# A change to a kernel

A Trainium2 kernel in raw Bass. Each change is traced through the code before it is run; then its result is given, and at the end why.

## The inputs

From the reference program:

~~~python
D_MODEL = 1024
BATCH = 1
SEQ = 512
DEPTH = 2
CHUNK = 64
HEAD_DIM = 64
NORM_EPS = 1e-6
D_RWKV = D_MODEL // 2
N_RWKV_HEADS = D_RWKV // HEAD_DIM
D_CONV = D_MODEL // 2
CONV_WIDTH = 31
LORA_DECAY = 64
LORA_ICLR = 64
LORA_GATE = 128
GN_EPS = 1e-5 * HEAD_DIM
CONV_LN_EPS = 1e-5
COLS_RWKV = 3 * D_RWKV + LORA_DECAY + LORA_ICLR + LORA_GATE
COLS_A = COLS_RWKV + 2 * D_CONV
N_FOX_HEADS = D_MODEL // HEAD_DIM
D_FOX = N_FOX_HEADS * HEAD_DIM
COLS_C = 4 * D_FOX + N_FOX_HEADS
Q_BLOCK = 128
D_FF = 2816
N_A_LAYERS = (DEPTH + 1) // 2
N_C_LAYERS = DEPTH // 2
GRID_W = 64
ROPE_THETA = 10000.0
EPS = 1e-6
MLA_HEADS = 6
MLA_NOPE = 64
MLA_ROPE = 32
MLA_V = 64
MLA_Q_RANK = 256
MLA_KV_RANK = 128
GQA_HEADS = 6
GQA_KV_HEADS = 2
GQA_DIM = 64
GMLP_GROUPS = 4
GMLP_DIM = 64
GMLP_CHUNK = 128
W_A = MLA_HEADS * MLA_V
W_B = GQA_HEADS * GQA_DIM
W_C = GMLP_GROUPS * GMLP_DIM
D_MIX = W_A + W_B + W_C
D_IN = 1568
MEM_TOKENS = 256
MEM_HEADS = 4
MEM_DIM = 128
CONV_W = 3
def setup_inputs(seed=0):
    out = dict(first_inputs(seed))
    for name, value in second_inputs(seed + 1).items():
        if name != "x":
            out[name + "_2"] = value
    return out
def setup_inputs(seed=0):
    import zlib
    import numpy as np
    out = dict(_drawn_inputs(seed))
    spreads = {}
    factors = {'a_lnx_g': 5.072,
     'c_q_norm_g': 7.198,
     'c_k_norm_g': 7.938,
     'mla_q_norm_2': 8.0,
     'gqa_q_norm_2': 8.0,
     'gqa_k_norm_2': 8.0,
     'gmlp_v_norm_2': 5.163,
     'gmlp_b_s_2': 5.412,
     'mem_x_norm_2': 8.0,
     'mem_kv_norm_2': 8.0,
     'ffn_conv_b_2': 8.0}
    for name, (base, spread) in spreads.items():
        noise = np.random.default_rng([zlib.crc32(name.encode()), seed]).standard_normal(out[name].shape)
        drawn = base * np.exp(spread * noise) if base else spread * noise
        out[name] = __import__('jax').numpy.asarray(drawn.astype(out[name].dtype))
    for name, factor in factors.items():
        out[name] = (out[name] * factor).astype(out[name].dtype)
    return out
~~~

## The kernel

This version passes the check below. Parts that the changes do not touch are left out, as marked.

~~~python
from contextlib import ExitStack
import numpy as np
import concourse.bass as bass
from concourse import mybir
ALU = mybir.AluOpType
ACT = mybir.ActivationFunctionType
AX = mybir.AxisListType
F32 = mybir.dt.float32
F32R = mybir.dt.float32r
P128 = 128
T = 512
TT = T // P128
# ... lines 13 to 15 left out
FT = FF // P128
# ... lines 17 to 55 left out
def build(nc, dram, out, phases, final=True):
    ctx = ExitStack()
    with ctx:
# ... lines 59 to 65 left out
        X = sb("X", [128, DT, T])
# ... lines 67 to 73 left out
        WK = sb("WK", [128, 38, T])
# ... lines 75 to 77 left out
        OMU = sb("OMU", [128, 18])
        CON = sb("CON", [128, NCON])
        ST = sb("ST", [128, 3, 64])
        AS = sb("AS", [128, 4, 8])
        NRM = sb("NRM", [128, 2, TT])
        PST = sb("PST", [128, 2, TT])
        PS = ctx.enter_context(nc.psum_tensor("PS", [128, 8, 512], F32))
# ... lines 85 to 88 left out
        def S(name):
            if name not in sems:
                sems[name] = ctx.enter_context(nc.semaphore(name))
            return sems[name]
# ... lines 93 to 97 left out
        ident, ones, blk = con("ident"), con("ones"), con("blk")
# ... lines 99 to 129 left out
        def panels(eng, where, body, start=0, count=None):
# ... lines 131 to 154 left out
        def split_hi(act, slot, half, m):
# ... lines 156 to 158 left out
            nc.scalar.activation(WHI[:, slot, :], RAW[:, slot, :], ACT.Copy).then_inc(S("w_hi"), 1)
        def split_lo(dve, slot, half, m):
            dve.wait_ge(S("w_hi"), m + 1)
            nc.vector.tensor_tensor(WLO[:, slot, :], RAW[:, slot, :], WHI[:, slot, :].bitcast(F32), ALU.subtract).then_inc(S("w_lo"), 1)
        def ahead(split, eng, p, s_):
            if isinstance(p.N, int) and p.N + s_ + 2 >= NT:
                return
            split(eng, p.nslot(s_), p.nhalf(s_) + 1, p.N + (s_ + 2))
# ... lines 167 to 169 left out
        def bank(slot, i=0):
            return PS[:, 4 * slot + i, :]
        def feature_hi(pe, p, s_, hi, ks, first, i=0, n=T, fresh=None):
# ... lines 173 to 187 left out
        def feature_piece(pe, p, s_, hi, lo, ks, first, last, i=0, n=T, fresh=None):
# ... lines 189 to 260 left out
        def token_piece(pe, p, s_, hi, lo, ks, cols, first, last, tiles=TT):
# ... lines 262 to 285 left out
        def norm_square(act, pos, k):
            wait_x(act, pos, k)
            if pos < len(plan):
                gain = input_gain(*plan[pos][:2])
                nc.scalar.activation(WK_R[:, XHI + k, :], X[:, k, :], ACT.Copy, scale=gain(k)).then_inc(S("norm_hi"), 1)
            nc.scalar.activation(SC[:, k, :], X[:, k, :], ACT.Square).then_inc(S("norm_squares"), 1)
# ... lines 292 to 320 left out
        def running(dve, name, at, squares, sq_at, d):
            if 0 < d < DT - 1:
                dve.wait_ge(S(squares), sq_at + d + 1)
                if d > 1:
                    dve.wait_ge(S(name), at + d - 1)
                nc.vector.tensor_tensor(SC[:, 0, :], SC[:, 0, :], SC[:, d, :], ALU.add).then_inc(S(name), 1)
        def early(pos):
            return pos > 0 and plan[pos - 1][0] in ("mixb", "mem", "ffnc")
        def late(pos):
            return pos < len(plan) and plan[pos][0] == "ffn" and not early(pos)
# ... lines 331 to 333 left out
        def norm_root(act, n, P0):
            act.wait_ge(S("norm_sum"), n + 1)
            nc.scalar.activation(NRM[:, 0, :], PS[:, 4 * (1 - P0 % 2) + 3, 0:T:128], ACT.Sqrt, bias=eps[:, 0:1], scale=1.0 / D).then_inc(S("norm_root"), 1)
# ... lines 337 to 342 left out
        def norm_act(act, pos, n, P0):
# ... lines 344 to 346 left out
            if not early(pos):
# ... lines 348 to 353 left out
        def norm_copy(act, n, P0):
            act.wait_ge(S("norm_spread"), n + 1)
            nc.scalar.activation(RS[:, 1, :], PS[:, 4 * (1 - P0 % 2) + 2, :], ACT.Copy).then_inc(S("norm_rs"), 1)
        early_before = [0]
        for pos in range(len(plan) + 1):
            early_before.append(early_before[-1] + early(pos))
        def norm_recip(dve, n):
            dve.wait_ge(S("norm_root"), n + 1)
            nc.vector.reciprocal(NRM[:, 1, :], NRM[:, 0, :]).then_inc(S("norm_recip"), 1)
        def norm_dve(dve, n, gain):
            for k in range(DT):
                dve.wait_ge(S("norm_hi"), DT * n + k + 1)
                nc.vector.scalar_tensor_tensor(out=H_LO[:, k, :], in0=X[:, k, :], scalar=gain(k), in1=WK_R[:, XHI + k, :].bitcast(F32),
# ... lines 367 to 386 left out
        def out_product(pe, kind, p, hi, lo, fresh, between=None):
# ... lines 388 to 411 left out
        def joint_pool(pool, pos):
# ... lines 413 to 418 left out
            else:
                pool.wait_ge(S("at_pv"), b["unit"] + 8 * TT)
# ... lines 421 to 446 left out
        def joint_act(act, pos):
            act.wait_ge(S("joint_done"), joints[pos] + 1)
            nc.scalar.activation(joint_kept, PS[:, joint_bank(pos), :], ACT.Copy).then_inc(S("joint_copied"), 1)
        def mem_pool(pool):
            pool.wait_ge(S("piece_done"), 2 * FT)
            pool.dma_start(mem_raw, dram["m_mem"]).then_inc(S("mem_loaded"), 16)
# ... lines 453 to 461 left out
        def mem_act(act, where, d):
            if d == 1:
                act.wait_ge(S("mem_loaded"), 16)
                nc.scalar.activation(mem_squares, mem_raw, ACT.Square).then_inc(S("mem_squares"), 1)
            if d == 4:
                act.wait_ge(S("mem_sum"), 1)
                nc.scalar.activation(mem_root, PS[:, mem_sum_bank(where), 0:MEM], ACT.Sqrt, bias=eps[:, 0:1], scale=1.0 / D).then_inc(S("mem_root"), 1)
        def mem_dve(dve, d):
# ... lines 470 to 475 left out
            if d == 5:
                dve.wait_ge(S("mem_root"), 1)
                nc.vector.reciprocal(mem_recip, mem_root).then_inc(S("mem_recip"), 1)
# ... lines 479 to 483 left out
        def post_pe(pe, kind, where, m, hi, lo, fresh):
# ... lines 485 to 500 left out
            else:
                for _ in range(3):
                    pe.matmul(PS[:, 4 * last.slot + 3, :], ident, con("reset"), start=True, stop=True)
# ... lines 504 to 507 left out
        def post_act(act, kind, where, m, pos, gain):
            n = len(out_pieces(kind))
            for d in range(DT):
# ... lines 511 to 517 left out
                if d < DT - 1:
                    nc.scalar.activation(F[:, d, :], bank(p.slot), ACT.Copy, scale=gain(d)).then_inc(S("panel_out"), 1)
# ... lines 520 to 523 left out
            nc.scalar.activation(PST[:, 0, :], PS[:, 4 * p.slot + 1, 0:T:128], ACT.Sqrt, bias=eps[:, 0:1], scale=1.0 / D).then_inc(S("post_root"), 1)
            nc.scalar.activation(F[:, DT - 1, :], bank(p.slot), ACT.Copy, scale=gain(DT - 1)).then_inc(S("panel_out"), 1)
        def post_dve(dve, kind, where, m):
            last = len(out_pieces(kind)) - 1
            for d in range(DT):
                p = out_panel(where, d)
                for s_ in range(last):
                    ahead(split_lo, dve, p, s_)
                running(dve, "post_running", (DT - 2) * m, "post_squares", DT * m, d - 1)
                if d < DT - 1:
                    ahead(split_lo, dve, p, last)
# ... lines 535 to 537 left out
            nc.vector.reciprocal(PST[:, 1, :], PST[:, 0, :]).then_inc(S("post_recip"), 1)
            ahead(split_lo, dve, p, last)
            dve.wait_ge(S("post_spread"), m + 1)
            def add(k):
                dve.wait_ge(S("post_scaled"), DT * m + k + 1)
                nc.vector.tensor_tensor(X[:, k, :], X[:, k, :], F[:, k, :], ALU.add).then_inc(S("x_post"), 1)
# ... lines 544 to 569 left out
        def res_dve(dve, kind, where, after):
            for d in range(DT):
                p, last = out_panel(where, d), len(out_pieces(kind)) - 1
                for s_ in range(last):
                    ahead(split_lo, dve, p, s_)
                out_done(dve, p, kind)
                nc.vector.tensor_tensor(X[:, d, :], X[:, d, :], bank(p.slot), ALU.add).then_inc(S("panel_out"), 1)
                if after:
                    running(dve, "norm_running", (DT - 2) * early_before[after[0]], "norm_squares", DT * after[1], d - 1)
                ahead(split_lo, dve, p, last)
        def parts_act(act, made, at, n, hi0):
            for k in range(n):
                made(act, k)
                nc.scalar.activation(WK_R[:, hi0 + k, :], H[:, k, :], ACT.Copy).then_inc(S("mix_hi"), 1)
        def parts_dve(dve, at, n, hi0):
            for k in range(n):
                dve.wait_ge(S("mix_hi"), at + k + 1)
# ... lines 587 to 594 left out
        def ffn_pe(pe, n, b):
            g = group(b, "ffn", 0)
            panels(pe, g, lambda p: first_tiles(pe, p, b["norm"], 2), 0, 1)
            if b["norm"] == 0:
                pe.wait_ge(S("const_loaded"), 16)
            if late(b["norm"]):
                second_tiles(pe, ffn_panel(b, 1), ffn_panel(b, 0), b["norm"])
                panels(pe, g, lambda p: two_tiles(pe, p), 2)
            else:
                panels(pe, g, lambda p: two_tiles(pe, p), 1)
        def ffn_act(act, n, b):
            apart = late(b["norm"])
            def one(p):
# ... lines 608 to 622 left out
                nc.scalar.activation(at_tile(WK_R, 8, p.e), at_tile(HID, 0, p.e), ACT.Copy).then_inc(S("hidden_hi"), 1)
            panels(act, group(b, "ffn", 0), one, 0, 2)
            panels(act, group(b, "ffn", 0), one, 2)
        def ffn_dve(dve, n, b):
            apart = late(b["norm"])
            def one(p):
                first, second = p.is_first(), isinstance(p.e, int) and p.e == 1
                gate, up = SC[:, p.slot, :], SC[:, 2 + p.slot, :]
                if not (apart and second):
                    ahead(split_lo, dve, p, 0)
                if apart and first:
                    norm_tree(dve, b["norm"])
                    ahead(split_lo, dve, p, 1)
                    norm_recip(dve, b["norm"])
                    ahead(split_lo, dve, ffn_panel(b, 1), 0)
# ... lines 638 to 641 left out
                if not (apart and first):
                    ahead(split_lo, dve, p, 1)
                dve.wait_ge(S("piece_done"), p.N + 2)
                nc.vector.tensor_tensor(up, bank(p.slot, 1), RS[:, 1, :], ALU.mult).then_inc(S("panel_out"), 1)
# ... lines 646 to 651 left out
            panels(dve, group(b, "ffn", 0), one, 0, 2)
            panels(dve, group(b, "ffn", 0), one, 2)
# ... lines 654 to 662 left out
        env = dict(nc=nc, S=S, X=X, H=H, HS=HS, SC=SC, HID=HID, WK=WK, WK_R=WK_R, SC_R=SC_R, H_LO=H_LO, HID_LO=HID_LO, XHI=XHI, RS=RS, VEC=VEC, VH=VH, OMU=OMU,
                   CON=CON, ST=ST, AS=AS, PS=PS, vec=vec, con=con, ident=ident, ones=ones, blk=blk, flat=flat,
                   panels=panels, load_pieces=load_pieces, pe_bank=pe_bank, bank=bank, eps=eps, dram=dram, group=group,
                   feature_piece=feature_piece, token_piece=token_piece, h_fresh=h_fresh, two_tiles=two_tiles,
                   first_tiles=first_tiles, first_tokens=first_tokens, norm_copy=norm_copy, NRM=NRM, RAW=RAW, WHI=WHI, WLO=WLO,
                   h_hi=h_hi, h_lo=h_lo, h_hi_t=h_hi_t, h_lo_t=h_lo_t, ahead=ahead, split_hi=split_hi, split_lo=split_lo,
# ... lines 669 to 679 left out
        def _(sp):
            sp.dma_start(VEC[:], dram["vec"]).then_inc(S("vec_loaded"), 16)
            for i in range(DT // 2):
                sp.dma_start(X[:, 2 * i:2 * i + 2, :], dram["x"][:, 2 * i:2 * i + 2, :]).then_inc(S(f"x_loaded{i}"), 16)
# ... lines 684 to 696 left out
            else:
# ... lines 698 to 700 left out
                sp.dma_start(out, X[:]).then_inc(S("stored"), 16)
# ... lines 702 to 735 left out
        def _(dve):
# ... lines 737 to 742 left out
            split_lo(dve, 0, 0, 0)
            split_lo(dve, 1, 0, 1)
# ... lines 745 to 763 left out
            if final:
                norm_recip(dve, NN)
                dve.wait_ge(S("norm_spread"), NN + 1)
                for k in range(DT):
                    nc.vector.scalar_tensor_tensor(out=H[:, k, :], in0=X[:, k, :], scalar=vec("fin", k), in1=PS[:, 4 * (1 - NP_ % 2) + 2, :],
                                                   op0=ALU.mult, op1=ALU.mult).then_inc(S("out_made"), 1)
        @block.tensor
        def _(pe):
            for pos, (kind, idx, n, b) in enumerate(plan):
# ... lines 773 to 783 left out
                fresh = "mix_hi", "mix_lo", b["mix"]
# ... lines 785 to 798 left out
    def __init__(self, P0, N0, e, P, N, half):
        self.P0, self.N0, self.e, self.P, self.N, self.half = P0, N0, e, P, N, half
        self.slot = P0 % 2
    def nslot(self, s):
        return (self.N0 + s) % 2
    def nhalf(self, s):
        return self.half + (self.N0 % 2 + s) // 2
    def is_first(self):
        return isinstance(self.e, int) and self.e == 0
class Steps:
    def __init__(self, eng, sem, at=0):
        self.eng, self.sem, self.n = eng, sem, at
    def sig(self, ins):
        ins.then_inc(self.sem, 1)
        self.n += 1
    def done(self, *instructions):
        for i in instructions:
            self.sig(i)
        self.eng.wait_ge(self.sem, self.n)
def memory_attention(env, spec):
    S, PS, AS, nc, ident = env["S"], env["PS"], env["AS"], env["nc"], env["ident"]
    heads, n = spec["heads"], spec["keys"]
    N = heads * TT
# ... lines 822 to 840 stand in the diff
            pe.wait_ge(S("at_copied"), U + 1)
            if t == 0 and h >= 2:
                pe.wait_ge(S("mix_lo"), at + h - 1)
            for b in range(n // 128):
# ... lines 845 to 894 stand in the diff
    N = pairs * TT
    def unit(u):
        return u // TT, u % TT, keys(u % TT)
    def stat(i, U, n=2, j=0):
        o = 2 * (U % 4) + j
        return AS[:, i, o:o + n]
    def score_banks(u):
        o = 2 * ((u + 1) % 2)
        return slice(o, o + 2)
    def pe(pe, U0, norm0, out0, free=None, beside=None, released=None):
        def scores(u):
            g, t, n = unit(u)
            U = U0 + u
            if u == 1 and free:
                pe.wait_ge(S("panel_out"), free)
            if u >= 2:
                pe.wait_ge(S("at_exp"), U - 1)
            products = spec["products"](g, t, n)
            for k, pair in enumerate(products):
                for i, (q, k_) in enumerate(pair):
                    mm = pe.matmul(PS[:, score_banks(u).start + i, 0:n], q, k_, start=(k == 0), stop=(k == len(products) - 1))
            mm.then_inc(S("at_scores"), 1)
        def turn(u):
            g, t, n = unit(u)
            U = U0 + u
            pe.wait_ge(S("at_norm"), norm0 + u + 1)
            if u >= 1:
                pe.wait_ge(S("at_copied"), U)
            for i in range(2):
                for b in range(n // 128):
                    mm = pe.transpose(PS[:, 4 + i, 128 * b:128 * b + 128], spec["P"](u % 4, i)[:, 128 * b:128 * b + 128], ident)
            mm.then_inc(S("at_turned"), 1)
        def pv(u):
            g, t, n = unit(u)
            U = U0 + u
            pe.wait_ge(S("at_copied"), U + 1)
            if t == 0 and g >= 2:
                pe.wait_ge(S("at_out"), out0 + TT * (g - 1))
            if t == 0 and released:
                released(g)
            for b in range(n // 128):
                for i in range(2):
                    mm = pe.matmul(PS[64 * i:64 * i + 64, 6 + g % 2, 128 * t:128 * t + 128], spec["v"](g, i, b),
                                   spec["PT"](u % 2, i)[:, 128 * b:128 * b + 128],
                                   start=(t == 0 and b == 0), stop=(t == TT - 1 and b == n // 128 - 1))
            mm.then_inc(S("at_pv"), 1)
        for u in range(N + 4):
            if u < N:
                scores(u)
            if 0 <= u - 3 < N:
                turn(u - 3)
            if 0 <= u - 4 < N:
                pv(u - 4)
            if beside:
                beside(u)
    def act(act, U0, out, beside=None):
        for u in range(N + 6):
            if 0 <= u - 3 < N:
                w = u - 3
                g, t, n = unit(w)
                act.wait_ge(S("at_turned"), U0 + w + 1)
                if w >= 2:
                    act.wait_ge(S("at_pv"), U0 + w - 1)
                nc.scalar.activation(spec["PT2"](w % 2)[:, :, 0:n], PS[:, 4:6, 0:n], ACT.Copy).then_inc(S("at_copied"), 1)
            if u < N:
                g, t, n = unit(u)
                U = U0 + u
                act.wait_ge(S("at_max"), U + 1)
                if u >= 4:
                    act.wait_ge(S("at_turned"), U - 3)
                for i in range(2):
                    e = nc.scalar.activation(spec["P"](u % 4, i)[:, 0:n], PS[:, score_banks(u).start + i, 0:n], ACT.Exp, bias=stat(1, U, 1, i),
                                             accum_out=stat(2, U, 1, i))
                e.then_inc(S("at_exp"), 1)
            if u >= 5 and (u - 5) % TT == TT - 1:
                out((u - 5) // TT)
            if beside:
                beside(u)
    def dve(dve, U0, late=None, beside=None, ready=None):
        for u in range(N + 7):
            if u < N:
                g, t, n = unit(u)
                U, banks = U0 + u, score_banks(u)
                dve.wait_ge(S("at_scores"), U + 1)
                if spec.get("causal") is not None:
                    o = PS[:, banks, n - 128:n]
                    nc.vector.tensor_tensor(o, o, spec["causal"].unsqueeze(1).to_broadcast([128, 2, 128]), ALU.add).then_inc(S("at_masked"), 1)
                    dve.wait_ge(S("at_masked"), u + 1)
                nc.vector.reduce_max(stat(1, U), PS[:, banks, 0:n], AX.X, negate=True).then_inc(S("at_max"), 1)
            if 0 <= u - 1 < N:
                w = u - 1
                g, t, n = unit(w)
                dve.wait_ge(S("at_exp"), U0 + w + 1)
                nc.vector.reciprocal(stat(3, U0 + w), stat(2, U0 + w)).then_inc(S("at_recip"), 1)
                dve.wait_ge(S("at_recip"), U0 + w + 1)
                for i in range(2):
                    p = spec["P"](w % 4, i)[:, 0:n]
                    o = nc.vector.tensor_scalar(p, p, stat(3, U0 + w, 1, i), None, ALU.mult)
                o.then_inc(S("at_norm"), 1)
            if u >= 5 and (u - 5) % TT == TT - 1:
                g = (u - 5) // TT
                dve.wait_ge(S("at_pv"), U0 + TT * (g + 1))
                if ready:
                    ready(g)
                spec["out"](g, PS[:, 6 + g % 2, :]).then_inc(S("at_out"), TT)
# ... lines 1000 to 1004 left out
    return dict(pe=pe, act=act, dve=dve, n=N)
def turning(env, name, nf, src, rows=None, banks=(7, 3)):
    S, PS, ident = env["S"], env["PS"], env["ident"]
    rows = rows or (lambda f: 128)
    T_ = 4
    def pe(pe, at):
        for f in range(nf):
            if f >= 2:
                pe.wait_ge(S(name + "_placed"), at + f - 1)
            for t in range(T_):
                mm = pe.transpose(PS[0:rows(f), banks[f % 2], 128 * t:128 * t + 128], src(f, t), ident)
            mm.then_inc(S(name + "_turned"), 1)
    def reader(eng, at, put):
        for f in range(nf):
            eng.wait_ge(S(name + "_turned"), at + f + 1)
            put(f, PS[0:rows(f), banks[f % 2], :]).then_inc(S(name + "_placed"), 1)
    return pe, reader
def make_ffnc(env):
    S, PS, HID, SC, H, vec, nc = (env[k] for k in ("S", "PS", "HID", "SC", "H", "vec", "nc"))
    bank, panels = env["bank"], env["panels"]
# ... lines 1025 to 1029 left out
    def pe(pe, idx, n, b):
        g = env["group"](b, "ffnc", 0)
        panels(pe, g, lambda p: env["first_tiles"](pe, p, b["norm"], 2), 0, 1)
        panels(pe, g, lambda p: env["two_tiles"](pe, p), 1)
    def ends_apart(eng, g, one):
        panels(eng, g, lambda p: one(p, first=True), 0, 1)
        panels(eng, g, one, 1, FT - 2)
        panels(eng, g, lambda p: one(p, last=True), FT - 1)
    def act(act, idx, n, b):
        WK_R = env["WK_R"]
        def one(p, first=False, last=False):
            e = p.e
            for part in range(2):
                if part == 1 or first:
                    env["ahead"](env["split_hi"], act, p, part)
                if part == 0 and first:
                    env["norm_copy"](act, b["norm"], b["P"])
                if part == 0:
                    act.wait_ge(S("cgate_scaled"), e + (FT * n + 1))
                else:
                    act.wait_ge(S("panel_out"), p.P + 1)
                nc.scalar.activation(SC[:, 4 * p.slot + part, :], SC[:, 4 * p.slot + 2 + part, :], ACT.Identity,
                                     bias=vec("fcb", idx * 2 * FT + part * FT + e),
                                     scale=vec("fcw", (idx * 3 + 1) * 2 * FT + part * FT + e)).then_inc(S("centre_tap"), 1)
            act.wait_ge(S("conv_step"), e * 4 + (STEPS * n + 2))
            nc.scalar.activation(SC[:, 4 * p.slot, :], SC[:, 4 * p.slot, :], ACT.Silu).then_inc(S("csilu_done"), 1)
            if not last:
                env["ahead"](env["split_hi"], act, p, 2)
            act.wait_ge(S("hidden_made"), e + (FT * b["hidden"] + 1))
            nc.scalar.activation(at_tile(WK_R, 8, e), at_tile(HID, 0, e), ACT.Copy).then_inc(S("hidden_hi"), 1)
        ends_apart(act, env["group"](b, "ffnc", 0), one)
    def dve(dve, idx, n, b):
        WK_R, HID_LO = env["WK_R"], env["HID_LO"]
        def one(p, first=False, last=False):
            e = p.e
            for part in range(2):
                if part == 1 or first:
                    env["ahead"](env["split_lo"], dve, p, part)
# ... lines 1068 to 1086 left out
            if not last:
                env["ahead"](env["split_lo"], dve, p, 2)
# ... lines 1089 to 1092 left out
    return dict(sp=sp, pe=pe, act=act, dve=dve)
def make_mem(env):
    S, PS, WK, nc, flat = (env[k] for k in ("S", "PS", "WK", "nc", "flat"))
    bank = env["bank"]
    NHM = 4
    WK_R = env["WK_R"]
    HI0 = 0
    qT = WK[:, 12:16, :]
    kT = flat(WK, 16, NHM * MEM).rearrange("p (h t) -> p h t", h=NHM)
    V = flat(WK, 18, 2 * 512).rearrange("p (b v) -> p b v", b=2)
    H_LO = env["H_LO"]
    att = memory_attention(env, dict(
        heads=NHM, keys=MEM,
        q=lambda h, t: qT[:, h, 128 * t:128 * t + 128], k=lambda h: kT[:, h, :], v=lambda h, b: V[:, b, 128 * h:128 * h + 128],
        P=lambda i: WK[:, 20 + i, :], PT=lambda i: WK[:, 24 + i, :], hi=lambda h: WK_R[:, HI0 + h, :], lo=lambda h: H_LO[:, h, :]))
    def sp(sp, idx, n, b):
        dram = env["dram"]
        load, group = env["load_pieces"], env["group"]
        load(sp, group(b, "mem", 0), lambda e, s_: dram["m_qk"][idx, e])
        load(sp, group(b, "mem", 1), lambda e, s_: dram["m_o"][idx, e])
    def pool(pool, idx, n, b):
        pool.wait_ge(S("kv_stored0"), 16 * 3)
        pool.wait_ge(S("kv_stored1"), 16 * 2)
        pool.wait_ge(S("joint_stored"), 16 * 3)
        pool.wait_ge(S("norm_squares"), DT * (b["norm"] + 1))
        pool.dma_start(flat(WK, 16, 4 * T), env["kv_dram"][idx]).then_inc(S("mem_loaded"), 16)
    def pe(pe, idx, n, b):
# ... lines 1120 to 1146 stand in the diff
    return dict(sp=sp, pool=pool, pe=pe, act=act, dve=dve, hi0=HI0)
def make_mixc(env):
    S, PS, SC, HID, WK, H, ST, vec, nc, flat = (env[k] for k in ("S", "PS", "SC", "HID", "WK", "H", "ST", "vec", "nc", "flat"))
    bank, eps, con = env["bank"], env["eps"], env["con"]
    NF = 16
    tok = lambda r, a: flat(r, a, TT * D).rearrange("p (t c) -> p t c", t=TT)
    q_tok, k_tok, v_tok, gate = tok(HID, 0), tok(HID, 8), tok(WK, 0), WK[:, 8:16, :]
    WK_R, HID_LO, SC_R, H_LO = env["WK_R"], env["HID_LO"], env["SC_R"], env["H_LO"]
    q_hi, q_lo, k_lo = WK_R[:, 16:24, :], HID_LO[:, 8:16, :], SC_R
    logf, cum, tmp = HID[:, 18, :], HID[:, 19, :], env["RS"][:, 0, :]
    cum_parts, sel = HID_LO[:, 20, :], HID_LO[:, 21, 0:64]
    HI0 = 8
    qg = ST[:, 2, 0:1]
    TURNS = [(0, 1), (2, 3), (4, 5), (6, 7), (8, 9), (10, 11, 12), (13, 14, 15), ()]
    TURN_BANKS = (2, 3, 6, 7)
    def k_hi(f):
        return WK_R[:, 24 + f, :] if f < 6 else HID_LO[:, 10 + f, :]
    def products(g, t, n):
        qs = slice(128 * t, 128 * t + 128)
        both = [(2 * g + i, slice(HD * i, HD * i + HD), 32 * i + 2 * g + i) for i in range(2)]
        return [[(q_hi[r, g, qs], k_hi(g)[r, 0:n]) for h, r, o in both],
                [(q_hi[r, g, qs], k_lo[r, g, 0:n]) for h, r, o in both],
# ... lines 1169 to 1172 left out
    def out_hi(g):
        return nc.scalar.activation(WK_R[:, HI0 + g, :], H[:, g, :], ACT.Copy)
    def out_lo(eng, g):
        return eng.tensor_tensor(H_LO[:, g, :], H[:, g, :], WK_R[:, HI0 + g, :].bitcast(F32), ALU.subtract)
    att = pair_attention(env, dict(
        pairs=NF // 2, keys=lambda t: 128 * (t + 1), products=products, causal=con("causal"),
        v=lambda g, i, b: v_tok[:, b, HD * (2 * g + i):HD * (2 * g + i) + HD],
        P=lambda j, i: HID[:, 2 * j + i, :], PT=lambda j, i: WK[:, 32 + 2 * j + i, :], PT2=lambda j: WK[:, 32 + 2 * j:34 + 2 * j, :],
# ... lines 1181 to 1190 left out
    def pe(pe, idx, n, b):
        P = b["P"]
        def one(p):
            env["pe_bank"](pe, p)
            for s_ in range(2):
                env["token_piece"](pe, p, s_, env["h_hi_t"], env["h_lo_t"], range(4 * s_, 4 * s_ + 4), 256, s_ == 0, s_ == 1)
        g = env["group"](b, "mixc", 0)
        env["panels"](pe, g, lambda p: env["first_tokens"](pe, p, b["norm"], (range(4), range(4, 8)), 256), 0, 1)
        env["panels"](pe, g, one, 1)
        def logits(p):
            env["pe_bank"](pe, p)
            env["feature_piece"](pe, p, 0, env["h_hi"], env["h_lo"], range(DT), True, True)
        env["panels"](pe, env["group"](b, "mixc", 1), logits)
        def gate_piece(p, s_):
            slot = p.nslot(s_)
            pe.wait_ge(S("w_lo"), p.N + (s_ + 1))
            for half in range(2):
                o = bank(p.slot, half)
                w = [slice(256 * b_ + 128 * half, 256 * b_ + 128 * half + 128) for b_ in range(4)]
                for b_ in range(4):
                    pe.matmul(o, env["WHI"][:, slot, w[b_]], env["h_hi"](4 * s_ + b_), start=(s_ == 0 and b_ == 0), stop=False)
                    pe.matmul(o, env["WLO"][:, slot, w[b_]], env["h_hi"](4 * s_ + b_), start=False, stop=False)
                for b_ in range(4):
                    mm = pe.matmul(o, env["WHI"][:, slot, w[b_]], env["h_lo"](4 * s_ + b_), start=False, stop=(s_ == 1 and b_ == 3))
            mm.then_inc(S("piece_done"), 1)
        for i in range(4):
            p = gate_panel(b, i)
            env["pe_bank"](pe, p)
            for s_ in range(2):
                gate_piece(p, s_)
                for f in TURNS[2 * i + s_]:
                    pe.wait_ge(S("fox_scaled"), f // DT + 1)
                    if f >= 4:
                        pe.wait_ge(S("fox_lo"), f - 3)
                    for t in range(TT):
                        src = (k_tok, q_tok)[f // DT][:, t, 128 * (f % DT):128 * (f % DT) + 128]
                        mm = pe.transpose(PS[:, TURN_BANKS[f % 4], 128 * t:128 * t + 128], src, env["ident"])
                    mm.then_inc(S("fox_turned"), 1)
        pe.wait_ge(S("fox_lo"), 2 * DT)
        pe.wait_ge(S("fox_dve"), 8)
        att["pe"](pe, b["unit"], b["pair"], b["out"], P + 17)
    def act(act, idx, n, b):
        P = b["P"]
        ahead, hi = env["ahead"], env["split_hi"]
        for i, dst in enumerate((q_tok, k_tok, v_tok)):
            def one(p):
# ... lines 1237 to 1241 left out
                for t in range(TT):
                    d = dst[:, t, bass.ds((p.e - 4 * i) * 256, 256)]
                    o = nc.scalar.activation(d, PS[:, 4 * p.slot + t, 0:256], ACT.Copy, scale=env["NRM"][:, 1, t:t + 1])
                o.then_inc(S("panel_out"), 1)
            if i != 1:
                env["panels"](act, env["group"](b, "mixc", 0), one, 4 * i, 2)
            if i == 2:
                act.wait_ge(S("fox_sums"), 2)
                nc.scalar.activation(flat_st(1), flat_st(0), ACT.Sqrt, bias=eps[:, 0:1], scale=1.0 / HD).then_inc(S("fox_root"), 1)
            if i != 1:
                env["panels"](act, env["group"](b, "mixc", 0), one, 4 * i + 2, 2)
            else:
                env["panels"](act, env["group"](b, "mixc", 0), one, 4, 4)
# ... lines 1255 to 1259 left out
        env["panels"](act, env["group"](b, "mixc", 1), lambda p: ahead(hi, act, p, 0))
# ... lines 1261 to 1263 left out
        st.done(nc.scalar.activation(tmp, tmp, ACT.Exp, scale=-1.0))
        st.sig(nc.scalar.activation(tmp, tmp, ACT.Ln, bias=eps[:, 1:2]))
        def placed(fs):
            for f in fs:
                act.wait_ge(S("fox_turned"), f + 1)
                o, scale = (k_hi(f), vec("ckg", 0)) if f < DT else (q_hi[:, f - DT, :], qg)
                nc.scalar.activation(o, PS[:, TURN_BANKS[f % 4], :], ACT.Copy, scale=scale).then_inc(S("fox_hi"), 1)
        for i in range(4):
# ... lines 1272 to 1279 left out
            if i == 0:
                act.wait_ge(S("fox_cum"), 1)
                for half in (slice(0, 32), slice(64, 96)):
                    st.sig(nc.scalar.activation(cum_parts[half], cum[0:32], ACT.Copy, scale=-1.0))
# ... lines 1284 to 1286 left out
        att["act"](act, b["unit"], out_rounded)
# ... lines 1288 to 1290 left out
    def dve(dve, idx, n, b):
# ... lines 1292 to 1295 left out
        def split(p):
            for s_ in range(2):
                env["ahead"](env["split_lo"], dve, p, s_)
        def sums(i):
            dve.wait_ge(S("fox_squares"), i + 1)
            nc.vector.reduce_sum(SCST[:, 0, 64 * i:64 * i + 64].rearrange("p (t h) -> p t h", t=TT),
                                 tok(SC, 0).rearrange("p t (h c) -> p t h c", c=HD), AX.X).then_inc(S("fox_sums"), 1)
# ... lines 1303 to 1306 left out
        env["panels"](dve, g, split, 0, 5)
        sums(0)
        env["panels"](dve, g, split, 5, 4)
        sums(1)
        env["panels"](dve, g, split, 9, 1)
        dve.wait_ge(S("fox_root"), 1)
        st.done(nc.vector.reciprocal(SCST[:, 0, :], SCST[:, 1, :]))
        scaled(1, k_tok)
        env["panels"](dve, g, split, 10, 1)
        scaled(0, q_tok)
        env["panels"](dve, g, split, 11, 1)
        logits = env["group"](b, "mixc", 1)
        env["panels"](dve, logits, lambda p: env["ahead"](env["split_lo"], dve, p, 0))
# ... lines 1320 to 1328 left out
        for i in range(4):
            p = gate_panel(b, i)
            env["ahead"](env["split_lo"], dve, p, 0)
            if i == 0:
# ... lines 1333 to 1336 left out
                for half in range(2):
                    o = env["ident"][:, 64 * half:64 * half + 64]
                    st.sig(tt(sel[:, 32 * half:32 * half + 32], o[:, 0:32], o[:, 32:64], ALU.add))
            low(TURNS[2 * i])
            env["ahead"](env["split_lo"], dve, p, 1)
# ... lines 1342 to 1351 left out
        def out_rest(g):
            dve.wait_ge(S("mix_hi"), b["mix"] + g + 1)
            out_lo(nc.vector, g).then_inc(S("mix_lo"), 1)
        att["dve"](dve, b["unit"], out_rest)
    return dict(sp=sp, pe=pe, act=act, dve=dve, hi0=HI0)
def make_mixb(env):
    S, PS, SC, HID, WK, H, RS, vec, nc, flat = (env[k] for k in ("S", "PS", "SC", "HID", "WK", "H", "RS", "vec", "nc", "flat"))
    WK_R, HID_LO, H_LO = env["WK_R"], env["HID_LO"], env["H_LO"]
    eps, con, ones, ident = env["eps"], env["con"], env["ones"], env["ident"]
# ... lines 1361 to 1371 left out
    U = WK[:, 10:12, :]
# ... lines 1373 to 1410 left out
    att = pair_attention(env, dict(
        pairs=NG, keys=lambda t: T, products=products, v=values,
        P=lambda j, i: SC[:, 2 * j + i, :], PT=lambda j, i: HID[:, 11 + 2 * j + i, :], PT2=lambda j: HID[:, 11 + 2 * j:13 + 2 * j, :],
# ... lines 1414 to 1463 left out
    def pe(pe, idx, n, b):
        P = b["P"]
# ... lines 1466 to 1471 left out
        env["panels"](pe, g, lambda p: env["first_tokens"](pe, p, b["norm"], ZK, ZP), 0, 1)
        env["panels"](pe, g, one, 1)
        def latent(f, o):
            for t in range(TT):
                src = cq[:, t, 128 * f:128 * f + 128] if f < 2 else ckv[:, t, :]
                mm = pe.transpose(PS[:, o, 128 * t:128 * t + 128], src, ident)
# ... lines 1478 to 1495 left out
        def heads(fs):
            for f in fs:
                if f >= 4:
                    pe.wait_ge(S("heads_lo"), 16 * n + f - 3)
                for t in range(TT):
                    mm = pe.transpose(PS[0:head_rows(f), head_bank(b, f), 128 * t:128 * t + 128], head_src(f, t), ident)
# ... lines 1502 to 1542 left out
        def beside(u):
# ... lines 1544 to 1546 left out
            if u == att["n"] + 1:
# ... lines 1548 to 1554 left out
        att["pe"](pe, b["unit"], b["pair"], b["out"], None, beside, released)
# ... lines 1556 to 1560 left out
    def out_pe(pe, where, n, b, hi, lo):
        first = [env["out_panel"](where, d) for d in range(2)]
        def high(j, d):
            p, k = first[d], ORDER[j]
            slot, w, o = p.nslot(0), slice(128 * k, 128 * k + 128), env["bank"](p.slot)
            pe.wait_ge(S("mix_hi"), b["mix"] + j + 1)
            pe.matmul(o, env["WHI"][:, slot, w], hi(k), start=(j == 0), stop=False)
            pe.matmul(o, env["WLO"][:, slot, w], hi(k), start=False, stop=False)
        def low(j, d):
            p, k = first[d], ORDER[j]
            pe.wait_ge(S("mix_lo"), b["mix"] + j + 1)
# ... lines 1572 to 1592 left out
    def act(act, idx, n, b):
        P = b["P"]
        A, B = halves(b)
        ahead, hi = env["ahead"], env["split_hi"]
        copy = lambda o, x, scale=1.0: nc.scalar.activation(o, x, ACT.Copy, scale=scale)
# ... lines 1598 to 1603 left out
        def root(a, z, m):
            nc.scalar.activation(MST[:, 1, a:z], MST[:, 0, a:z], ACT.Sqrt, bias=eps[:, 0:1], scale=1.0 / m).then_inc(S("hyb_roots"), 1)
# ... lines 1606 to 1656 left out
        for f in range(16):
            if f == 10:
                act.wait_ge(S("gmlp_y"), 2 * (n + 1))
                for k in range(2):
                    nc.scalar.activation(GSQ[:, k, :], U[:, k, :], ACT.Square).then_inc(S("gmlp_squares"), 1)
# ... lines 1662 to 1667 left out
        def squared(g):
            act.wait_ge(*((S("at_out"), b["out"] + TT * (g + 1)) if g < NG - 1 else (S("at_pv"), b["unit"] + TT * NG)))
# ... lines 1670 to 1684 left out
    def dve(dve, idx, n, b):
# ... lines 1686 to 1688 left out
        ahead, rest = env["ahead"], env["split_lo"]
        r = MST[:, 0, :]
        def total(d, s):
            nc.vector.reduce_sum(d, s, AX.X).then_inc(S("hyb_sums"), 1)
# ... lines 1693 to 1707 left out
        pair = lambda x: x.rearrange("p t h (n two) -> p t h n two", two=2)
# ... lines 1709 to 1762 left out
        for f in range(16):
            if f == 6:
# ... lines 1765 to 1771 left out
                for gp in range(2):
                    tt(U[:, gp, :], U[:, gp, :], mixed[gp], ALU.mult).then_inc(S("gmlp_y"), 1)
# ... lines 1774 to 1778 left out
        nc.vector.reciprocal(MST[:, 0, 0:4], MST[:, 1, 0:4]).then_inc(S("gmlp_recip"), 1)
        def beside(u):
# ... lines 1781 to 1788 left out
            if u == 4:
                for j, k in enumerate((6, 7)):
                    dve.wait_ge(S("mix_hi"), b["mix"] + j + 1)
# ... lines 1792 to 1797 left out
        nc.vector.reciprocal(MST[:, 0, 44:52], MST[:, 1, 44:52]).then_inc(S("hyb_o_recip"), 1)
        dve.wait_ge(S("at_out"), b["out"] + att["n"])
        for j in range(7):
# ... lines 1801 to 1805 left out
            if j >= 1:
                k = ORDER[1 + j]
                dve.wait_ge(S("mix_hi"), b["mix"] + j + 2)
                tt(H_LO[:, k, :], H[:, k, :], WK_R[:, HI0 + k, :].bitcast(F32), ALU.subtract).then_inc(S("mix_lo"), 1)
    return dict(sp=sp, pool=pool, pe=pe, act=act, dve=dve, hi0=HI0, out_pe=out_pe)
def make_mixa(env):
    S, PS, SC, HID, WK, H, RS, ST, vec, nc, flat = (env[k] for k in ("S", "PS", "SC", "HID", "WK", "H", "RS", "ST", "vec", "nc", "flat"))
    eps, con, ones, blk, ident, bank, OMU = (env[k] for k in ("eps", "con", "ones", "blk", "ident", "bank", "OMU"))
# ... lines 1814 to 1864 left out
    for at, count in FILL.items():
# ... lines 1866 to 1899 left out
    def pool(pool, idx, n, b):
# ... lines 1901 to 1909 left out
        pool.dma_start(flat(HID, 8, DT * MEM), env["memn_dram"][0]).then_inc(S("mem_loaded"), 16)
        for g in range(5):
            if g == 2:
                pool.wait_ge(S("inverse"), 1)
                pool.wait_ge(S("wy_done"), 4)
                pool.dma_start(flat(HID, 16, DT * MEM), env["memn_dram"][1]).then_inc(S("mem_loaded"), 16)
# ... lines 1916 to 1922 left out
    def pe(pe, idx, n, b):
        P = b["P"]
# ... lines 1925 to 1947 left out
        def kv_unit(u):
# ... lines 1949 to 1952 left out
            if u % 64 == 0:
                pe.wait_ge(S("mem_loaded"), 32 + 16 * l)
# ... lines 1955 to 2148 left out
    def act(act, idx, n, b):
        P = b["P"]
# ... lines 2151 to 2161 left out
        for i, e in enumerate(ORDER):
# ... lines 2163 to 2182 left out
            if i in (AT[21] + 1, AT[21] + 2):
                act.wait_ge(S("glu_made"), 2)
                for f in (2 * (i - AT[21]) - 2, 2 * (i - AT[21]) - 1):
                    act.wait_ge(S("decay_sums"), 2 * f + 2)
                    sc.activation(e_in(f), cum[:, f, :], ACT.Exp, scale=-DECAY).then_inc(S("decays"), 1)
                    sc.activation(e_inv[:, f, :], cum[:, f, :], ACT.Exp, scale=DECAY).then_inc(S("decays"), 1)
                    sc.activation(sg[:, f, :], sg[:, f, :], ACT.Exp, scale=-DECAY).then_inc(S("decays"), 1)
            if i == AT[21] + 3:
                act.wait_ge(S("decays"), 12)
                for a in range(2):
                    sc.activation(ends[:, 2 * a:2 * a + 2, :], E_IN[:, a, 0:2, C - 1:T:C], ACT.Copy).then_inc(S("decays"), 1)
            if e < 14:
                act.wait_ge(S("proj_scaled"), shifts + 1)
                sc.activation(HID[:, e, :], SC[:, p.slot, :], ACT.Copy, scale=OMU[:, e:e + 1]).then_inc(S("shift_base"), 1)
# ... lines 2197 to 2200 left out
        def keep(*at):
            for g in groups_ended(at):
# ... lines 2203 to 2207 left out
                sc.activation(kept[g % 2], PS[:, KVB, :], ACT.Copy).then_inc(S("kv_copied"), 1)
# ... lines 2209 to 2219 left out
        for q in range(TT):
            act.wait_ge(S("wy_done"), q + 1)
            sc.activation(NV[:, q, :], PS[:, NVB[q], :], ACT.Copy).then_inc(S("wy_copied"), 1)
            keep("n", q)
        for q in range(TT):
            for half in range(2):
                act.wait_ge(S("wy_done"), 5 + 2 * q + half)
                both = WK[:, 17 + q:26 + q:8, 256 * half:256 * half + 256].rearrange("p w (h c) -> p h w c", c=64)
                sc.activation(both, PS[:, WZB[2 * q + half], :].rearrange("p (h w c) -> p h w c", w=2, c=64), ACT.Copy).then_inc(S("wy_copied"), 1)
            keep("wz", q)
        for half in range(2):
            for k, (dst, banks) in enumerate(((F2, FB), (E2, EB))):
# ... lines 2232 to 2234 left out
                for j in range(4):
                    o = dst[half].rearrange("p c h v -> p c (h v)")[:, j:8:4, :]
                    sc.activation(o, PS[:, banks[half][j], :].rearrange("p (c v) -> p c v", c=2), ACT.Copy).then_inc(S("ef_copied"), 1)
# ... lines 2238 to 2246 left out
        for f in range(4):
            sc.activation(y[:, f, :], PS[:, TB[f], :], ACT.Copy).then_inc(S("y_copied"), 1)
# ... lines 2249 to 2251 left out
        for f in range(4):
            act.wait_ge(S("gn_sums"), 4 + f + 1)
            sc.activation(sums[:, 8 * f:8 * f + 8], PS[:, TB[f], 0:T:64], ACT.Sqrt, bias=eps[:, 2:3], scale=1.0 / HD).then_inc(S("head_roots"), 1)
# ... lines 2255 to 2259 left out
        sc.activation(sums[:, 0:TT], PS[:, TB[1], 0:T:128], ACT.Sqrt, bias=eps[:, 3:4], scale=1.0 / 512).then_inc(S("head_roots"), 1)
        for f in range(4):
            act.wait_ge(S("ln_normed"), f + 1)
            sc.activation(H[:, 4 + f, :], acc[:, f, :], ACT.Silu, scale=vec("cln_g", f), bias=vec("cln_b", f)).then_inc(S("conv_out"), 1)
# ... lines 2264 to 2268 left out
    def dve(dve, idx, n, b):
        P = b["P"]
# ... lines 2271 to 2282 left out
        def kk_recip():
            dve.wait_ge(S("head_roots"), 1)
            ve.reciprocal(recips, sums).then_inc(S("head_recips"), 1)
# ... lines 2286 to 2421 left out
        ve.reciprocal(recips, sums).then_inc(S("head_recips"), 1)
# ... lines 2423 to 2426 left out
        for f in range(4):
            if f == 3:
                dve.wait_ge(S("head_roots"), 6)
                ve.reciprocal(recips[:, 0:TT], sums[:, 0:TT]).then_inc(S("head_recips"), 1)
# ... lines 2431 to 2438 left out
    return dict(sp=sp, pool=pool, pe=pe, act=act, dve=dve, hi0=HI0)
def makers():
    return dict(ffnc=make_ffnc, mem=make_mem, mixc=make_mixc, mixb=make_mixb, mixa=make_mixa)
# ... lines 2442 to 2529 left out
def kernel(**inputs):
# ... lines 2531 to 2534 left out
    dram = {n[3:]: nc.dram_tensor(n, a.shape, mybir.dt.from_np(a.dtype), kind="ExternalInput").ap()
# ... lines 2536 to 2543 left out
~~~

## The check

Each version is built for the chip and then run in the instruction-level simulator with its race detector on. The run must end, and the outputs must be finite and agree with the reference within bounds. A version can fail by a data race, a semaphore race, a deadlock, NaN or inf, wrong values, a read of memory that it has not written, or a refusal by the build. The simulator fills memory that was never written with NaN and refuses most reads of bytes that still belong to an earlier tile.

## Change 1, to the kernel above

~~~diff
--- before.py
+++ after.py
@@ -822,19 +822,40 @@
     P, PT = spec["P"], spec["PT"]
     def stat(i, U):
         return AS[:, i, U % 8:U % 8 + 1]
-    def pe(pe, U0, norm0, at):
-        def scores(u):
-            U = U0 + u
-            if u >= 3:
-                pe.wait_ge(S("at_exp"), U - 2)
-            pe.matmul(PS[:, u % 3, 0:n], spec["q"](u // TT, u % TT), spec["k"](u // TT), start=True, stop=True).then_inc(S("at_scores"), 1)
+    EARLY = 3
+    def scores(pe, U0, u):
+        U = U0 + u
+        if u >= 3:
+            pe.wait_ge(S("at_exp"), U - 2)
+        pe.matmul(PS[:, 1 + u % 3, 0:n], spec["q"](u // TT, u % TT), spec["k"](u // TT), start=True, stop=True).then_inc(S("at_scores"), 1)
+    def exponential(act, U0, u):
+        U = U0 + u
+        act.wait_ge(S("at_max"), U + 1)
+        if u >= 4:
+            act.wait_ge(S("at_turned"), U - 3)
+        nc.scalar.activation(P(u % 4)[:, 0:n], PS[:, 1 + u % 3, 0:n], ACT.Exp, bias=stat(1, U),
+                             accum_out=stat(2, U)).then_inc(S("at_exp"), 1)
+    def top(dve, U0, u):
+        U = U0 + u
+        dve.wait_ge(S("at_scores"), U + 1)
+        nc.vector.reduce_max(stat(1, U), PS[:, 1 + u % 3, 0:n], AX.X, negate=True).then_inc(S("at_max"), 1)
+    def normalised(dve, U0, w):
+        dve.wait_ge(S("at_exp"), U0 + w + 1)
+        nc.vector.reciprocal(stat(3, U0 + w), stat(2, U0 + w)).then_inc(S("at_recip"), 1)
+        dve.wait_ge(S("at_recip"), U0 + w + 1)
+        p = P(w % 4)[:, 0:n]
+        nc.vector.tensor_scalar(p, p, stat(3, U0 + w), None, ALU.mult).then_inc(S("at_norm"), 1)
+    def pe(pe, U0, norm0, at, projected):
+        turn_banks = (7, 4 * (projected % 2))
         def turn(u):
             U = U0 + u
             pe.wait_ge(S("at_norm"), norm0 + u + 1)
+            if u == 1:
+                pe.wait_ge(S("panel_out"), projected - 1)
             if u >= 2:
                 pe.wait_ge(S("at_copied"), U - 1)
             for b in range(n // 128):
-                mm = pe.transpose(PS[:, 3 + u % 2, 128 * b:128 * b + 128], P(u % 4)[:, 128 * b:128 * b + 128], ident)
+                mm = pe.transpose(PS[:, turn_banks[u % 2], 128 * b:128 * b + 128], P(u % 4)[:, 128 * b:128 * b + 128], ident)
             mm.then_inc(S("at_turned"), 1)
         def pv(u):
             h, t, U = u // TT, u % TT, U0 + u
@@ -845,50 +866,41 @@
                 mm = pe.matmul(PS[:, 5 + h % 2, 128 * t:128 * t + 128], spec["v"](h, b), PT(u % 3)[:, 128 * b:128 * b + 128],
                                start=(t == 0 and b == 0), stop=(t == TT - 1 and b == n // 128 - 1))
             mm.then_inc(S("at_pv"), 1)
-        for u in range(N + 4):
+        for u in range(EARLY, N + 4):
+            if u == N - TT:
+                pe.wait_ge(S("panel_out"), projected)
             if u < N:
-                scores(u)
+                scores(pe, U0, u)
             if 0 <= u - 3 < N:
                 turn(u - 3)
             if 0 <= u - 4 < N:
                 pv(u - 4)
-    def act(act, U0):
-        for u in range(N + 6):
+    def act(act, U0, projected):
+        turn_banks = (7, 4 * (projected % 2))
+        for u in range(EARLY, N + 6):
             if 0 <= u - 3 < N:
                 w = u - 3
                 act.wait_ge(S("at_turned"), U0 + w + 1)
                 if w >= 3:
                     act.wait_ge(S("at_pv"), U0 + w - 2)
-                nc.scalar.activation(PT(w % 3)[:, 0:n], PS[:, 3 + w % 2, 0:n], ACT.Copy).then_inc(S("at_copied"), 1)
+                nc.scalar.activation(PT(w % 3)[:, 0:n], PS[:, turn_banks[w % 2], 0:n], ACT.Copy).then_inc(S("at_copied"), 1)
             if u < N:
-                U = U0 + u
-                act.wait_ge(S("at_max"), U + 1)
-                if u >= 4:
-                    act.wait_ge(S("at_turned"), U - 3)
-                nc.scalar.activation(P(u % 4)[:, 0:n], PS[:, u % 3, 0:n], ACT.Exp, bias=stat(1, U),
-                                     accum_out=stat(2, U)).then_inc(S("at_exp"), 1)
+                exponential(act, U0, u)
             if u >= 5 and (u - 5) % TT == TT - 1:
                 h = (u - 5) // TT
                 act.wait_ge(S("at_pv"), U0 + TT * (h + 1))
                 nc.scalar.activation(spec["hi"](h), PS[:, 5 + h % 2, :], ACT.Copy).then_inc(S("mix_hi"), 1)
     def dve(dve, U0, at):
-        for u in range(N + 6):
+        for u in range(EARLY, N + 6):
             if u < N:
-                U = U0 + u
-                dve.wait_ge(S("at_scores"), U + 1)
-                nc.vector.reduce_max(stat(1, U), PS[:, u % 3, 0:n], AX.X, negate=True).then_inc(S("at_max"), 1)
-            if 0 <= u - 1 < N:
-                w = u - 1
-                dve.wait_ge(S("at_exp"), U0 + w + 1)
-                nc.vector.reciprocal(stat(3, U0 + w), stat(2, U0 + w)).then_inc(S("at_recip"), 1)
-                dve.wait_ge(S("at_recip"), U0 + w + 1)
-                p = P(w % 4)[:, 0:n]
-                nc.vector.tensor_scalar(p, p, stat(3, U0 + w), None, ALU.mult).then_inc(S("at_norm"), 1)
+                top(dve, U0, u)
+            if EARLY <= u - 1 < N:
+                normalised(dve, U0, u - 1)
             if u >= 5 and (u - 5) % TT == TT - 1:
                 h = (u - 5) // TT
                 dve.wait_ge(S("mix_hi"), at + h + 1)
                 nc.vector.tensor_tensor(spec["lo"](h), PS[:, 5 + h % 2, :], spec["hi"](h).bitcast(F32), ALU.subtract).then_inc(S("mix_lo"), 1)
-    return dict(pe=pe, act=act, dve=dve, n=N)
+    return dict(pe=pe, act=act, dve=dve, n=N, early=range(EARLY), scores=scores, exponential=exponential, top=top, normalised=normalised)
 def pair_attention(env, spec):
     S, PS, AS, nc, ident = env["S"], env["PS"], env["AS"], env["nc"], env["ident"]
     pairs, keys = spec["pairs"], spec["keys"]
@@ -1120,27 +1132,40 @@
         qk = env["group"](b, "mem", 0)
         def q_one(p):
             env["pe_bank"](pe, p)
+            if p.e == 3:
+                pe.wait_ge(S("mem_loaded"), 64 + 16 * n)
+                for u in att["early"]:
+                    att["scores"](pe, b["unit"], u)
             env["feature_piece"](pe, p, 0, env["h_hi"], env["h_lo"], range(DT), True, True)
         env["panels"](pe, qk, lambda p: env["first_tiles"](pe, p, b["norm"], 1), 0, 1)
         env["panels"](pe, qk, q_one, 1, 3)
-        pe.wait_ge(S("panel_out"), b["P"] + 4)
-        pe.wait_ge(S("mem_loaded"), 64 + 16 * n)
-        att["pe"](pe, b["unit"], b["pair"], b["mix"])
+        att["pe"](pe, b["unit"], b["pair"], b["mix"], b["P"] + 4)
     def act(act, idx, n, b):
         ahead, hi, qk = env["ahead"], env["split_hi"], env["group"](b, "mem", 0)
         env["panels"](act, qk, lambda p: ahead(hi, act, p, 0), 0, 1)
         env["norm_copy"](act, b["norm"], b["P"])
-        env["panels"](act, qk, lambda p: ahead(hi, act, p, 0), 1, 3)
-        att["act"](act, b["unit"])
+        env["panels"](act, qk, lambda p: ahead(hi, act, p, 0), 1, 2)
+        for u in att["early"]:
+            att["exponential"](act, b["unit"], u)
+        env["panels"](act, qk, lambda p: ahead(hi, act, p, 0), 3, 1)
+        att["act"](act, b["unit"], b["P"] + 4)
     def dve(dve, idx, n, b):
         qk = env["group"](b, "mem", 0)
         def q_one(p):
-            env["ahead"](env["split_lo"], dve, p, 0)
+            if p.e < 3:
+                env["ahead"](env["split_lo"], dve, p, 0)
+            else:
+                for u in att["early"]:
+                    att["top"](dve, b["unit"], u)
+                for u in att["early"]:
+                    att["normalised"](dve, b["unit"], u)
             if p.is_first():
                 dve.wait_ge(S("norm_rs"), b["norm"] + 1)
             dve.wait_ge(S("piece_done"), p.N + 1)
             nc.vector.scalar_tensor_tensor(out=at_tile(WK, 12, p.e), in0=bank(p.slot), scalar=128 ** -0.5, in1=env["RS"][:, 1, :],
                                            op0=ALU.mult, op1=ALU.mult).then_inc(S("panel_out"), 1)
+            if p.e == 3:
+                env["ahead"](env["split_lo"], dve, p, 0)
         env["panels"](dve, qk, q_one, 0, 1)
         env["panels"](dve, qk, q_one, 1, 3)
         att["dve"](dve, b["unit"], b["mix"])
~~~

### Trace

**Step 1. Hunks in order.**
- Hunk 1: `scores`, `exponential`, `top` and `normalised` become separate functions. Score banks move from `u % 3` (0 to 2) to `1 + u % 3` (1 to 3). `turn` moves from banks 3 and 4 to `turn_banks = (7, 4 * (projected % 2))` and gains a wait on `panel_out` at `u == 1`.
- Hunk 2: the three engine loops start at `EARLY = 3`. PE gains a `panel_out` wait at `u == N - TT`. Act copies from the new turn banks. DVE skips units 0 to 2 in `normalised`. The returned dict grows.
- Hunk 3 (`make_mem`): PE issues scores 0 to 2 before the projection of panel 3. Act runs three exponentials between panels 2 and 3. DVE runs tops and normalisations before evacuating panel 3, and its panel-3 `split_lo` moves behind the evacuation. The full `panel_out` wait before attention is removed.

**Step 2. Unit coverage.** heads = 4 and TT = 4 give N = 16.
- PE scores: 0, 1, 2 early, then 3..15. At u=3 the loop runs scores(3) and turn(0); at u=4, scores(4), turn(1), pv(0); the last trip u=19 runs pv(15). The skipped trips 0 to 2 held only scores.
- Act: trips 0 to 2 held only exponentials, and `u - 3 >= 0` first holds at 3.
- DVE: early normalises 0, 1, 2. At u=3, `EARLY <= 2` is false; u=4 normalises 3; u=16 normalises 15.

Each unit occurs once on each engine, in ascending order, so the counts of `at_scores`, `at_max`, `at_exp`, `at_recip` and `at_norm` are those of the old code.

**Step 3. Are q and k ready for the early scores?** Units 0 to 2 read head 0, WK tile 12, written by DVE at panel 0. PE runs `env["pe_bank"](pe, p)` first at e = 3. Its body is left out; as the guard of a two-slot bank it must await the evacuation of panel 1, a count of P+2, which covers panel 0. Keys are covered by `pe.wait_ge(S("mem_loaded"), 64 + 16 * n)`, the wait moved up unchanged. scores(3) is head 0 too; scores(4) needs head 1 (panel 1), covered by P+2.

**Step 4. Later q heads, after the removed wait `panel_out >= P + 4`.** Head 2 is first read by scores(8). At loop trip 4, turn(1) has waited `projected - 1` = P+3, so panel 2 is evacuated. Head 3 is first read by scores(12), and `if u == N - TT:` waits P+4 immediately before it. V is read in pv and comes with the same load as K. The removed wait is therefore replaced at every use.

**Step 5. PSUM banks.** Panel e uses bank 4·((P+e) % 2).
- P even: panels 0 and 2 in bank 0, panels 1 and 3 in bank 4; the odd turn bank is 4·((P+4)%2) = 0.
- P odd: panels 0 and 2 in bank 4, panel 3 in bank 0; the odd turn bank is 4.

The odd turn bank is thus always panel 2's, never panel 3's, and turn(1) waits P+3, the evacuation of panel 2. Panel 3 may still be unread then, in the other bank. Scores use 1 to 3, PV uses 5 and 6, turn(0) uses 7: all disjoint from 0 and 4. The Trainium skill's PSUM page says that two engines on one bank and quadrant collide even at different addresses; no bank here is shared with a live panel.

Could scores in bank 2 meet the norm spread, which Act copies from bank 2 or 6? The DVE evacuation of panel 0 waits `norm_rs`, which follows that copy, and step 3's wait follows the evacuation. Bank 3 or 7 holds the norm sum; its root is read before the spread can be made, so it is earlier still.

**Step 6. Who held bank 7 before?** The old mem attention did not touch it. The preceding mixer reads attention results from banks 6 and 7 in producing H, whose parts its out product consumes through `mix_hi` and `mix_lo` on this same PE queue. The joint bank is copied before `joint_stored`, on which the pool waits (48) before the load that PE awaits. The exact `joint_bank` is left out, but that chain covers any bank.

**Step 7. Recycling inside the attention.** scores(3) overwrites bank 1 and waits `at_exp >= U0 + 1`: exponential 0 has read it, and top(0) precedes that through `at_max`. turn(2) reuses bank 7 and waits `at_copied >= U0 + 1`; turn(3) needs U0+2. Exponential 4 rewrites P slot 0 and waits `at_turned >= U0 + 1`. Stat slots cycle over 8, and the slot's old reader precedes by the score waits. PT and the PV banks keep their waits.

**Step 8. SBUF written earlier than before.** Exponentials now write WK 20 to 22 while panel 3 still multiplies `h_hi`. Does `h_hi` overlap? `XHI` is defined in left-out lines. Two printed uses bear on it: ffn writes hidden highs from WK_R tile 8 for 22 tiles (8 to 29) while X's highs feed later panels, and mixc fills WK_R 16 to 29 and WK 8 to 15 while gate pieces read `h_hi`. With 38 tiles, 30 to 37 is the fitting place. Tiles 20 to 22 then lie clear of it, of q (12 to 15) and of K and V (16 to 19). Earlier matmuls reading those tiles finish first, since the Trainium skill's TensorE page says that matmuls complete in program order and the exponential follows score u. PT (24 to 26) is written only after turn(0), itself behind panel 3.

**Step 9. Can the new order cycle?** PE at e = 3 needs panel 1's evacuation and the load, then issues three scores with no `at_exp` wait. DVE at e = 2 does `split_lo` for panel-piece 4, needing Act's `split_hi` at e = 2, which comes before Act's exponentials. DVE evacuates panel 2, then tops 0 to 2 need only scores. Act's exponentials need the tops; DVE's normalisations need the exponentials. PE's panel 3 needs `w_lo` for piece 3, split by DVE at e = 1. Then DVE evacuates panel 3 and its `split_lo` waits for `w_hi`, made by Act after the exponentials. Act's panel-3 split may wait for panel 3's piece, which PE issues without needing it. The chain has no back edge.

**Step 10. Control in `q_one`.** `p.e == 3` and `p.e < 3` need integers. The body of `panels` is left out. ffn tests `isinstance(p.e, int) and p.e == 1` after `panels(..., one, 0, 2)`, so one pair gives integers; three panels are a pair and a tail. `b["P"] + 4` is an integer already used in a wait. Residual doubt stays on that unseen body.

**Step 11. The next phase.** Its first out panel, P+4, uses bank 4·(P%2), the odd turn bank. pv(15) waited `at_copied >= U0 + 16`, so Act has read every turn before PE gets there. Operands are the old kinds, on legal engines.

**Step 12. Weighing.** No fault was found. The riskiest new access is turn(1) into panel 2's bank with panel 3 unevacuated; `pe.wait_ge(S("panel_out"), projected - 1)` closes it. What remains open is the unseen `XHI`, `pe_bank` and `panels`. The forecast is a pass.

Verdict before the run: it passes the check (chance of passing: 88 in 100).

### Result

The version passed the check. It also gave the right result on a Trainium2 chip.

## Why change 1 passed

A near version failed with a data race:

~~~text
PsumBankConflict: PSUM bank conflict (core 0): DVE READ(PS) and the earlier PE WRITE(PS) both use PSUM bank 4, partitions 0-31, and nothing orders them: the earlier instruction is PE instruction #12995 and engine DVE is only synchronized with PE instructions through #12989.
Prior Instruction I-19433 :  PE Matmult out=[dt.float32@PS_set+2176:[[4096, 128], [1, 128]]] in=[dt.float32@CON_set:[[1536, 128], [1, 128]], dt.float32@WK_set+10880:[[19456, 128], [1, 128]]] start_tensor_calc=True stop_tensor_calc=True is_transpose=True tile_size=(128, 128) tile_position=(0, 0)  update:S[at_turned]++1
[cut]
~~~

From that version to this one:

~~~diff
--- before.py
+++ after.py
@@ -847,5 +847,5 @@
         nc.vector.tensor_scalar(p, p, stat(3, U0 + w), None, ALU.mult).then_inc(S("at_norm"), 1)
     def pe(pe, U0, norm0, at, projected):
-        turn_banks = (7, 4 * ((projected + 1) % 2))
+        turn_banks = (7, 4 * (projected % 2))
         def turn(u):
             U = U0 + u
@@ -877,5 +877,5 @@
                 pv(u - 4)
     def act(act, U0, projected):
-        turn_banks = (7, 4 * ((projected + 1) % 2))
+        turn_banks = (7, 4 * (projected % 2))
         for u in range(EARLY, N + 6):
             if 0 <= u - 3 < N:
~~~

The riskiest place is turn(1), which writes a projection bank while panel 3 may still be unread. Panels sit in bank 4·((P+e) % 2). With `projected` = P+4, `turn_banks = (7, 4 * (projected % 2))` picks panel 2's bank, and `pe.wait_ge(S("panel_out"), projected - 1)` waits for P+3, the evacuation of panel 2. Bank choice and wait count name the same panel.

The near version's `4 * ((projected + 1) % 2)` picks panel 3's bank, whose evacuation needs P+4, one more than turn(1) waits for. The message fits: the PE write at `PS_set+2176` is 4·512+128, bank 4, second block; its operand `WK_set+10880` is 21·512+128, P(1), which turns 1, 5, 9 and 13 read, with `is_transpose=True` and an update of `at_turned`. Turns 5, 9 and 13 wait for normalisations that DVE runs after evacuating panel 3, so it is turn(1). The DVE read is likely panel 3's `scalar_tensor_tensor` from `bank(p.slot)`; the message prints only its tensor, bank and partitions. DVE was ordered with PE only through #12989, against the write's #12995.

The rule comes from the message: two engines on one PSUM bank and the same partitions need an order. The Trainium skill's PSUM page agrees.

The trace in hindsight. The forecast was right. Step 5 decided it: it worked out both parities, placed the odd turn in panel 2's bank and matched that to the wait for P+3; step 12 named this as the riskiest access, and the near version changes the line that picks its bank. Step 3 rested on the left-out body of `pe_bank`, step 6 partly on the unseen `joint_bank`, step 8 on a guessed `XHI` range, step 9 on the left-out part of `split_hi`, and step 10 on the left-out body of `panels`. The pass settles that the `p.e` tests build and that the order does not deadlock; the right result in the simulator and on the chip shows no harmful overlap in this run, though the exact `XHI` tiles stay unprinted.

To carry over. When a change reuses one of two alternating PSUM banks before the last panel is evacuated, compute for both parities whose panel the bank holds, and check that the writer's wait count covers that panel's evacuation.
